# A change to a kernel

A Trainium2 kernel in raw Bass. Each change is traced through the code before it is run; then its result is given, and at the end why.

## The inputs

From the reference program:

~~~python
D_MODEL = 1024
BATCH = 1
SEQ = 512
DEPTH = 2
CTX_LEN = 256
GRID_W = 64
N_MIXERS = 2
N_HEADS = 8
HEAD_DIM = 64
V_DIM = 2 * HEAD_DIM
QK_WIDTH = N_HEADS * 2 * HEAD_DIM
V_WIDTH = N_HEADS * V_DIM
ROPE_THETA = 10000.0
ROPE_PAIRS = HEAD_DIM // 4
N_FOURIER_GROUPS = 4
FOURIER_GROUP = D_MODEL // N_FOURIER_GROUPS
D_FF = 2816
N_MOD = 9
Q_BLOCK = 128
EPS = 1e-6
N_ATTN_LAYERS = (DEPTH + N_MIXERS - 1) // N_MIXERS
N_FOURIER_LAYERS = DEPTH // N_MIXERS
DEPTH_2 = 1
NSA_HEADS = 8
NSA_KV_HEADS = 2
NSA_GROUP = NSA_HEADS // NSA_KV_HEADS
SWA_HEADS = 8
SWA_KV_HEADS = 2
SWA_GROUP = SWA_HEADS // SWA_KV_HEADS
NSA_WIDTH = NSA_HEADS * HEAD_DIM
SWA_WIDTH = SWA_HEADS * HEAD_DIM
NSA_KV_WIDTH = NSA_KV_HEADS * HEAD_DIM
SWA_KV_WIDTH = SWA_KV_HEADS * HEAD_DIM
CMP_LEN = 32
CMP_STRIDE = 16
CMP_HIDDEN = 256
SLC_LEN = 64
SLC_TOPK = 8
NSA_WINDOW = 256
SLC_QUERY_CHUNK = 64
SWA_WINDOW = 128
BAND_BLOCK = 128
N_GROUPS = 4
EXPERTS_PER_GROUP = 8
EXPERT_TOPK = 2
EXPERT_FF = 256
def setup_inputs(seed=0):
    out = dict(first_inputs(seed))
    for name, value in second_inputs(seed + 1).items():
        if name != "x":
            out[name + "_2"] = value
    return out
def setup_inputs(seed=0):
    import zlib
    import numpy as np
    out = dict(_drawn_inputs(seed))
    spreads = {}
    factors = {'attn_q_g': 4.855,
     'attn_k_g': 4.042,
     'attn_lam_q1': 3.201,
     'attn_lam_k1': 3.914,
     'attn_lam_q2': 3.43,
     'attn_lam_k2': 5.482,
     'norm_mix_g_2': 4.053,
     'cmp_pos_k_2': 6.729,
     'b_group_2': 27.456,
     'b_expert_2': 20.81,
     'norm_final_g_2': 8.048,
     'cmp_pos_v_2': 5.382,
     'sinks_2': 8.0,
     'norm_ffn_g_2': 5.878}
    for name, (base, spread) in spreads.items():
        noise = np.random.default_rng([zlib.crc32(name.encode()), seed]).standard_normal(out[name].shape)
        drawn = base * np.exp(spread * noise) if base else spread * noise
        out[name] = jnp.asarray(drawn.astype(out[name].dtype))
    for name, factor in factors.items():
        out[name] = (out[name] * factor).astype(out[name].dtype)
    return out
~~~

## The kernel

This version passes the check below. Parts that the changes do not touch are left out, as marked.

~~~python
from collections import namedtuple
from contextlib import ExitStack
import numpy as np
import concourse.bass as bass
from concourse import mybir
F32 = mybir.dt.float32
F32R = mybir.dt.float32r
ALU = mybir.AluOpType
ACT = mybir.ActivationFunctionType
AX_X = mybir.AxisListType.X
ds = bass.ds
P = 128
D = 1024
KD = D // P
NX = 512
NY = 256
NT = NX + NY
# ... lines 18 to 22 left out
CMP_BLOCKS = NX // CMP_STRIDE - CMP_LEN // CMP_STRIDE + 1
# ... lines 24 to 31 left out
HEADS = 8
HD = 64
KT = NT // P
LAMBDA_INIT = 0.2
SLOTS = 3
SLOT = 2 * KD * P
# ... lines 38 to 40 left out
        self.sem = ctx.enter_context(nc.semaphore(name))
        self.at = 0
class Ring:
    def __init__(self, ctx, nc):
        self.buf = ctx.enter_context(nc.sbuf_tensor("weights", [P, SLOTS, SLOT], F32))
# ... lines 46 to 65 left out
def build(nc, io, ctx):
    def sb(name, shape, at=ctx, dtype=F32):
# ... lines 68 to 71 left out
    ring_at = nc.sbuf_base - SLOTS * SLOT * 4
    ps = ctx.enter_context(nc.psum_tensor("ps", [P, 8, 512], F32))
# ... lines 74 to 78 left out
    mod_gain = [sb(f"mod_gain{i}", [P, 3, KD, 2 - i]) for i in range(2)]
# ... lines 80 to 91 left out
    gains2 = sb("gains2", [P, 3, KD, 1])
# ... lines 93 to 98 left out
    kc_sb = sb("kc", [P, CMP_BLOCKS])
    vc_sb = sb("vc", [CMP_BLOCKS, 2, HD])
# ... lines 101 to 110 left out
    def placed(name, at, shape, dtype=F32):
        return nc.alloc_sbuf_tensor_at(name, shape, dtype, offset=area + at)[:]
# ... lines 113 to 128 left out
    hbuf = h = big = work = rope = mod_w = cond_row = None
    def stage_buffers(tag, which=("big", "work"), own=None):
        nonlocal hbuf, h, big, work, rope, mod_w, cond_row
        own = ExitStack() if own is None else own
        if "big" in which:
            big = sb("big" + tag, [P, 16 * D], own)
            rope = sb("rope" + tag, [P, 4, NX], own)
        if "work" not in which:
            return own
        hbuf = sb("hbuf" + tag, [P, KD * NT], own)
        h = hbuf[:].rearrange("p (k n) -> p k n", k=KD)
        work = sb("work" + tag, [P, 12 * NT], own)
        mod_w = [work[:, b * 3 * D:(b + 1) * 3 * D].rearrange("p (a k) -> p a k", a=3) for b in range(2)]
        cond_row = work[:, 6 * D:8 * D].rearrange("p (c k) -> p c k", c=2)
        return own
    loaded = count("inputs_loaded")
    tables = count("tables_landed")
    proj_done = [count(f"head_product{s}") for s in range(2)]
    raw_done = [count(f"head_copied{s}") for s in range(2)]
# ... lines 148 to 166 left out
    slab_done = [count(f"slab_product{s}") for s in range(2)]
# ... lines 168 to 193 left out
    fm = {n: count(("mixer_" if n[:3] == "wo_" else "first_") + n) for n in ("scaled", "in_high", "in_low", "w_high",
        "w_low", "product", "evacuated", "head_summed", "head_swapped", "rows_rooted", "rows_ready", "head_turned",
        "head_cos", "head_ready", "head_step", "tables_ready", "v_high", "v_low", "v_product",
        "v_evacuated", "lambda_exp", "scores", "top", "exp", "differences", "turned",
        "turned_copied", "values_done", "out_copied", "out_squared", "out_summed", "out_root", "out_spread",
        "out_normed", "out_high", "out_low", "wo_high", "wo_low", "wo_product", "wo_added",
# ... lines 200 to 205 stand in the diff
        scalar.wait_ge(nm["summed"].sem, i + (nm["summed"].at + 1))
# ... lines 207 to 224 left out
    def keep_busy(pe, n, bank=4):
# ... lines 226 to 270 left out
    def steps_done(eng):
        eng.wait_ge(dve_chain.sem, dve_chain.at)
    def prefetch(sync, first, used):
        for s, src in first:
            sync.wait_ge(ring.used[s], used[s])
            sync.dma_start(ring.buf[:, s, 0:src.shape[1]], src).then_inc(ring.landed[s], 16)
    def first_gu(name, i):
        return [(s, io[name + "_gu"][i, s]) for s in range(2)]
    def open_counts(eng, counts):
        for c in counts:
            eng.sem_inc(c.sem, 1)
# ... lines 282 to 301 left out
        at = ds(tile, n)
# ... lines 303 to 323 left out
    def opening(nxt, scratch, homes, w_high, h_high, h_low, gain, shift):
# ... lines 325 to 342 left out
        opened = {"pe": turn_done + proj_done + slab_done,
                  "vector": hidden_low + act_done + added + mod_used + [mod_summed],
                  "scalar": raw_done + exp_done + turn_ev}
        for counts in opened.values():
# ... lines 347 to 357 left out
        def first_slab(sync, s):
            src = nxt[s][1]
            sync.dma_start(ring.buf[:, s, 0:src.shape[1]], src).then_inc(ring.landed[s], 16)
# ... lines 361 to 434 left out
        def scalar_part(scalar):
# ... lines 436 to 438 left out
            def high(c, k):
# ... lines 440 to 481 left out
        def vector_part(vector):
# ... lines 483 to 503 left out
            def low(c, k):
# ... lines 505 to 526 left out
            vector.reciprocal(inverse[:, 1, 0:NT // P], inverse[:, 0, 0:NT // P]).then_inc(nm["rooted"].sem, 1)
# ... lines 528 to 541 left out
        tables.at = 32
        mod_landed[0].at, mod_landed[1].at = 32, 48
        silu_done.at = 1
        loaded.at = 16
        small_landed.at = 32
        return Opening(order, sync_part, sums, before_step, before_second, scalar_part, vector_part)
    def split_ahead(eng, phases, split, item, before=None, early=False, pause=None):
# ... lines 549 to 580 left out
    def feed_forward(name, i, cols, gain, shift, gate, nxt, mod=None, opened=None, table=None):
        nonlocal mod_w, cond_row
        tag = f"_{name}_{i}"
        own = ExitStack()
        h_high, h_low = (sb(f"h_{p}{tag}", [P, KD, cols], own, F32R) for p in ("high", "low"))
# ... lines 586 to 590 left out
        a_high, a_low = (sb(f"hidden_{p}{tag}", [P, cuts[0], cols], own, F32R) for p in ("high", "low"))
        hidden_at = nc.sbuf_base - 2 * cuts[0] * cols * 4
        w_high, w_low = (sb(f"weights_{p}{tag}", [P, 2, SLOT], own, F32R) for p in ("high", "low"))
# ... lines 594 to 631 left out
        def sum_mod_turn(vector, b, u, first_u, part=sum_mod):
            n, before = MOD_TURN[mod][b], 3 * b
            c = 2 if first_u < both_until else 1
            sums = u * (per * c) + (m0 + (2 - c) * both_until * per + (before + n) * c)
            if part is sum_mod:
                sum_mod(vector, mod, b, u * per + (first_tile + before), n, u * 16 + (l0[b] + 16), sums, c)
            elif part is store_mod:
                store_mod(vector, mod, b, u * per + (first_tile + before), n, sums, c)
# ... lines 640 to 642 left out
        def gate_up(s, j, c):
# ... lines 644 to 652 stand in the diff
                    slab = w[i, ds(t * 2 + (slab0 + 2 + s), 1), :, left:right].rearrange("a p n -> (a p) n")
# ... lines 654 to 656 left out
                for j, ph in enumerate(phases):
                    kind, turns, n1, turn0 = ph[:4]
                    first = 0
                    if j == 0:
                        first = 1
                        load_slab(ph, 0, 0)
                        if table is not None:
                            sync.dma_start(table[0], table[1].rearrange("p k n -> p (k n)")).then_inc(tables.sem, 16)
                        if mod is not None:
                            sync.wait_ge(in_low.sem, j0 + KD * ns)
                            sync.dma_start(cond_row, io["cond"][:, 0:conds, :]).then_inc(small_landed.sem, 16)
                            sync.dma_start(bmod[:], io["b_mod"][mod]).then_inc(small_landed.sem, 16)
                            sync.dma_start(normg[:], io["norm_g"][mod]).then_inc(small_landed.sem, 16)
# ... lines 670 to 694 left out
            def _(pe):
# ... lines 696 to 705 left out
                def slab(ph, t, s, first):
# ... lines 707 to 749 left out
                    mm.then_inc(slab_done[s].sem, 1)
# ... lines 751 to 769 left out
                if ns == 1:
# ... lines 771 to 776 stand in the diff
                    scalar.wait_ge(slab_done[s].sem, t + (c0[s] + ph[2]))
                    scalar.activation(w_high[:, s, 0:n], ring.buf[:, s, 0:n], ACT.Copy).then_inc(high_done[s].sem, 1)
                def item(ph, t, s):
                    kind, turn0 = ph[0], ph[3]
                    if kind == "gate_up":
                        scalar.wait_ge(slab_done[s].sem, t + (c0[s] + ph[2] + 1))
# ... lines 783 to 812 left out
                                early_high(scalar, w_high, 1, k - 1, n0)
# ... lines 814 to 819 stand in the diff
                def split(ph, t, s):
                    n = ph[7][1] - ph[7][0]
                    vector.wait_ge(high_done[s].sem, t + (b0[s] + ph[2] + 1))
                    vector.tensor_tensor(w_low[:, s, 0:n], ring.buf[:, s, 0:n], w_high[:, s, 0:n].bitcast(F32),
                                         ALU.subtract).then_inc(ring.used[s], 1)
                def item(ph, t, s):
# ... lines 826 to 838 left out
                    else:
                        vector.wait_ge(slab_done[s].sem, t + (c0[s] + ph[2] + 1))
# ... lines 841 to 899 left out
        if mod is not None:
# ... lines 901 to 904 left out
        for s in range(2):
            ring.n[s] += slabs_of_slot
            high_done[s].at += slabs_of_slot
            slab_done[s].at += slabs_of_slot
# ... lines 909 to 914 stand in the diff
    def own_rows(c):
        return bones[:, c * HD:c * HD + 1].to_broadcast([P, NX])
    def advance(counts, n):
        for c in counts:
            c.at += n
    def first_mixer(nxt):
        gain, shift, gate = mod_gain[0][:, 1], chunk(0, 3), chunk(0, 5)
# ... lines 922 to 925 left out
        full = placed("first_h", 0, [P, KD, NT])
        rope = placed("rope_tables", 24 * K1, [P, 4, NX])
# ... lines 928 to 939 left out
        for name, at in homes.items():
# ... lines 941 to 960 left out
        UNITS = 4 * KT
# ... lines 962 to 971 left out
        def w_low(eng, i):
            s = i // 2 % 2
            eng.wait_ge(fm["w_high"].sem, i + 1)
            high, low = split[home_of[i]]
            if i == 3:
                eng.wait_ge(fm["w_low"].sem, 3)
            eng.tensor_tensor(low, ring.buf[:, s, i % 2 * T1:(i % 2 + 1) * T1], high.bitcast(F32), ALU.subtract)\
# ... lines 979 to 987 stand in the diff
                for i in range(2, 14):
                    s = i % 2
                    src = io["w_qk"][i] if i < 8 else io["w_v"][i - 8] if i < 12 else io["w_o"][i - 12]
                    if i < 10:
                        sync.wait_ge(fm["w_low"].sem, 2 * i - 2)
# ... lines 993 to 996 left out
            def _(pe):
                sum_squares(pe, NT)
                spread_roots(pe, NT)
                keep_busy(pe, 9)
                def weights(i):
                    pe.wait_ge(fm["w_low"].sem, i + 1)
# ... lines 1003 to 1019 left out
                def turn_head(i):
                    hd, which = i % HEADS, i // HEADS
                    pe.wait_ge(fm["rows_ready"].sem, 1 + which)
                    if i > 0:
                        pe.wait_ge(fm["head_ready"].sem, i)
# ... lines 1025 to 1065 left out
                for z in range(UNITS):
# ... lines 1067 to 1072 left out
                    else:
                        pe.wait_ge(fm["v_evacuated"].sem, z - 3)
# ... lines 1075 to 1083 left out
                    if z in BK:
# ... lines 1085 to 1090 stand in the diff
                    if last_use(i) is not None:
                        scalar.wait_ge(fm["product"].sem, last_use(i) + 1)
                    scalar.activation(split[home_of[i]][0], ring.buf[:, s, i % 2 * T1:(i % 2 + 1) * T1], ACT.Copy)\
                        .then_inc(fm["w_high"].sem, 1)
# ... lines 1095 to 1156 left out
                for z in range(UNITS):
                    scalar.wait_ge(fm["v_product"].sem, z + 1)
                    v, m = z // KT, z % KT
                    scalar.activation(V[:, m, v * 2 * P:(v + 1) * 2 * P], ps[:, z % 4, 0:2 * P], ACT.Copy)\
                        .then_inc(fm["v_evacuated"].sem, 1)
# ... lines 1162 to 1167 left out
                        v_split(2 + z // KT)
# ... lines 1169 to 1174 stand in the diff
                    hd, which = i % HEADS, i // HEADS
                    T = (Q, K)[which]
                    gpsimd.wait_ge(fm["head_swapped"].sem, i + 1)
                    gpsimd.tensor_tensor(T[:, hd, 0:NX], T[:, hd, 0:NX], rope[:, which, :], ALU.mult)\
                        .then_inc(fm["head_cos"].sem, 1)
            @block.vector
            def _(vector):
# ... lines 1182 to 1212 left out
                def finish_head(i):
# ... lines 1214 to 1216 left out
                    if i > 0:
                        vector.wait_ge(fm["head_ready"].sem, i)
# ... lines 1219 to 1230 left out
                    vector.tensor_tensor(T[:, hd, 0:NX], part, ps[:, 7, :], ALU.mult).then_inc(fm["head_ready"].sem, 1)
# ... lines 1232 to 1272 left out
                vector.wait_ge(fm["head_ready"].sem, 2 * HEADS)
# ... lines 1274 to 1278 left out
        sc = ps[:, 0:4, :].rearrange("p (c b) n -> p c (b n)", c=2)
# ... lines 1280 to 1288 stand in the diff
                    sync.dma_start(ring.buf[:, s, :], io["w_o"][i]).then_inc(ring.landed[s], 16)
                prefetch(sync, nxt, [n + 2 for n in n1])
            @block.tensor
            def _(pe):
                def scores(u):
                    hd, q = u // QT, u % QT
                    if u > 0:
                        pe.wait_ge(fm["top"].sem, 2 * u)
# ... lines 1297 to 1350 left out
                def three(m, k):
# ... lines 1352 to 1357 left out
                    if k == KD - 1:
                        mm.then_inc(fm["wo_product"].sem, 1)
# ... lines 1360 to 1373 left out
                pe.wait_ge(fm["wo_added"].sem, 6)
# ... lines 1375 to 1380 stand in the diff
                    if q == 0 and hd > 1:
                        scalar.wait_ge(fm["values_done"].sem, hd - 1)
                    scalar.activation(aT[hd % 2][:, :, q * P:(q + 1) * P], tp[:, 0:NT].rearrange("p (m n) -> p m n", m=KT),
# ... lines 1384 to 1389 left out
                def wo_split(s):
                    scalar.wait_ge(ring.landed[s % 2], 16 * (n1[s % 2] + s // 2 + 1))
                    if s >= 2:
                        scalar.wait_ge(fm["wo_product"].sem, 2 * (s - 2) + 2)
# ... lines 1394 to 1418 left out
                for m in range(KD):
                    if m == KD - 1:
                        scalar.activation(warm[:, 0:1], eps[:], ACT.Sqrt)
                    scalar.wait_ge(fm["wo_added"].sem, m + 1)
                    square_tile(scalar, m, xy[:, m, 0:NX], NX)
            @block.vector
            def _(vector):
                def output(hd):
                    vector.wait_ge(fm["values_done"].sem, hd + 1)
                    vector.tensor_copy(O[:, hd, :], ps[:, 6, :]).then_inc(fm["out_copied"].sem, 1)
                def wo_split(s):
# ... lines 1430 to 1432 left out
                def residual(m):
                    vector.wait_ge(fm["wo_product"].sem, m + 1)
# ... lines 1435 to 1497 left out
                residual(6)
                add_square(vector, 6, NX)
                residual(7)
                vector.wait_ge(fm["wo_added"].sem, KD)
        squares_taken()
        for s in range(2):
            ring.n[s] += 2
        for name, n in (("wo_high", 4), ("wo_low", 4), ("wo_product", KD), ("wo_added", KD)):
            fm[name].at += n
    feature_table = ring.buf[:, 2, 0:D]
    def fourier_mixer(nxt):
        gain, shift, gate = mod_gain[1][:, 1], chunk(1, 3), chunk(1, 5)
# ... lines 1510 to 1512 left out
        Y_high, Y_low = (placed(f"fourier_{p}", at * K1, [P, groups, TT, C], F32R) for p, at in (("high", 0), ("low", 32)))
        full = placed("fourier_input", 48 * K1, [P, KD, NX])
        cd_high, cd_low = (placed(f"dft_feature_{p}", at * K1, [P, 2, C], F32R) for p, at in (("high", 64), ("low", 68)))
        cn = placed("dft_token", 88 * K1, [P, 2 * TT, NX])
        cn_high, cn_low = (placed(f"dft_token_{p}", at * K1, [P, 2 * TT, NX], F32R) for p, at in (("high", 72), ("low", 88)))
        h_high, h_low = (placed(f"fourier_h_{p}", at * K1, [P, KD, NX], F32R) for p, at in (("high", 104), ("low", 120)))
        F_high, F_low = (placed(f"fourier_out_{p}", at * K1, [P, KD, NX], F32R) for p, at in (("high", 104), ("low", 120)))
        w_high = [nc.alloc_sbuf_tensor_at("fourier_w_high0", [P, SLOT], F32R, offset=ring_at + 2 * SLOT * 4)[:]] + \
            [placed(f"fourier_w_high{n}", 16 * (n - 1) * K1, [P, SLOT], F32R) for n in (1, 2, 3)]
        w_low = [placed("fourier_w_low0", 64 * K1, [P, SLOT], F32R)] + \
            [placed(f"fourier_w_low{n}", (16 * n - 8) * K1, [P, SLOT], F32R) for n in (1, 2, 3)]
        names = (scaled, in_high, in_low, nm["early_high"], nm["early_low"], proj_done[0], raw_done[0], raw_done[1],
                 fm["wo_high"], fm["wo_low"], fm["wo_product"], fm["wo_added"])
# ... lines 1526 to 1534 stand in the diff
                    sync.wait_ge(ring.used[n % 2], n0[n % 2] + 1)
                    sync.dma_start(ring.buf[:, n % 2, :], io["w_f"][n]).then_inc(ring.landed[n % 2], 16)
                prefetch(sync, nxt, [n + 2 for n in n0])
            @block.tensor
            def _(pe):
# ... lines 1540 to 1547 left out
                for u in range(units):
# ... lines 1549 to 1552 left out
                    if u >= 6:
                        pe.wait_ge(low.sem, b0 + u - 5)
# ... lines 1555 to 1559 left out
                for m in range(KD):
                    g, half = m // 2, m % 2 * P
                    pe.wait_ge(low.sem, b0 + max(TT * (g + 1), units + m - 5))
# ... lines 1563 to 1568 left out
                def out(m, k):
# ... lines 1570 to 1573 left out
                    if k == KD - 1:
                        mm.then_inc(fm["wo_product"].sem, 1)
                for n in range(4):
                    pe.wait_ge(fm["wo_low"].sem, k0 + n + 1)
                    pe.sem_inc(ring.used[n % 2], 1)
                    if n == 0:
                        pe.wait_ge(low.sem, b0 + units + 6)
                        for k in range(KD):
                            pe.wait_ge(low.sem, b0 + units + k + 1)
# ... lines 1583 to 1589 left out
                            out(m, k)
# ... lines 1591 to 1596 stand in the diff
                        .then_inc(in_high.sem, 1)
                def evacuate(i):
                    scalar.wait_ge(product.sem, p0 + i + 1)
                    bank = ps[:, i % 6, :]
                    if i < units:
                        scalar.activation(Y_high[:, i // TT, i % TT, :], bank, ACT.Copy).then_inc(high.sem, 1)
                    else:
                        scalar.activation(F_high[:, i - units, :], bank, ACT.Copy).then_inc(high.sem, 1)
# ... lines 1605 to 1611 left out
                scalar.activation(cd_high.rearrange("p k n -> p (k n)"), feature_table, ACT.Copy).then_inc(nm["early_high"].sem, 1)
# ... lines 1613 to 1629 left out
                for m in range(KD):
# ... lines 1631 to 1634 left out
                    scalar.wait_ge(fm["wo_added"].sem, r0 + m + 1)
# ... lines 1636 to 1641 stand in the diff
                    .then_inc(nm["early_low"].sem, 1)
# ... lines 1643 to 1648 left out
            def _(vector):
# ... lines 1650 to 1657 left out
                def evacuate(i):
                    vector.wait_ge(high.sem, a0 + i + 1)
                    bank = ps[:, i % 6, :]
                    if i < units:
                        at = (slice(None), i // TT, i % TT, slice(None))
                        vector.tensor_tensor(Y_low[at], bank, Y_high[at].bitcast(F32), ALU.subtract).then_inc(low.sem, 1)
                    else:
                        k = i - units
                        vector.tensor_tensor(F_low[:, k, :], bank, F_high[:, k, :].bitcast(F32), ALU.subtract).then_inc(low.sem, 1)
# ... lines 1667 to 1670 left out
                def residual(m):
                    vector.wait_ge(fm["wo_product"].sem, o0 + m + 1)
# ... lines 1673 to 1700 left out
        squares_taken()
        tables.at += 32
        for c, n in zip(names, (KD, KD, KD, 5, 5, units + KD, units + KD, units + KD, 4, 4, KD, KD)):
            c.at += n
        for n in range(2):
            ring.n[n] += 2
    def mixer_inputs(gain, F, G, full, split_h, split_w, V2, kcT, vc, nxt):
        TT, LP, NB, K1 = NX // P, CMP_LEN // 2, CMP_BLOCKS, 1024
        phases = [("queries", 2, 0, F[:, 0:8], HD ** -0.5, ACT.Copy), ("keys", 2, 2, F[:, 8:16], 1.0, ACT.Copy),
                  ("gates", 4, 4, G, 1.0, ACT.Sigmoid)]
        turns = 8
        h_high, h_low = split_h
        w_high, w_low = split_w
        w = io["w_in"]
        raw = ring.buf[:].rearrange("p s n -> p (s n)")[:, 0:KD * 3 * P].rearrange("p (k n) -> p k n", k=KD)
        v_low = nc.alloc_sbuf_tensor_at("value_w_low", [P, KD, 3 * P], F32R, offset=ring_at)[:]
        v_parts = [(0, 5, nc.alloc_sbuf_tensor_at("value_w_high0", [P, 5, 3 * P], F32R, offset=ring_at + 2 * SLOT * 4)[:]),
# ... lines 1718 to 1722 left out
        spare = ring.buf[:, 1, SLOT // 2:]
# ... lines 1724 to 1727 left out
        n0 = list(ring.n)
        norm_names = (scaled, in_high, in_low)
# ... lines 1730 to 1738 stand in the diff
                sync.dma_start(dist, io["dist"]).then_inc(tables.sem, 16)
                with sync.Fori(0, turns - 1) as t:
# ... lines 1741 to 1744 left out
                def hidden_weights(v):
                    sync.wait_ge(proj_done[v].sem, p0[v] + 2 * turns)
# ... lines 1747 to 1753 left out
                sync.wait_ge(proj_done[0].sem, p0[0] + 2 * turns + 7)
                prefetch(sync, nxt, [n + turns for n in n0])
            @block.tensor
            def _(pe):
# ... lines 1758 to 1760 left out
                def slab(t, s, first):
                    if not first:
                        pe.wait_ge(ring.used[s], t + (n0[s] + 1))
                    pe.wait_ge(raw_done[s].sem, t * 2 + r0[s])
                    def three(j, k):
# ... lines 1766 to 1770 left out
                        if k == KD - 1:
                            mm.then_inc(proj_done[s].sem, 1)
# ... lines 1773 to 1788 left out
                def hidden(v):
# ... lines 1790 to 1794 left out
                    mm.then_inc(proj_done[0].sem, 1)
                def values(m):
# ... lines 1797 to 1803 left out
                    mm.then_inc(proj_done[0].sem, 1)
# ... lines 1805 to 1814 left out
                for s in range(2):
                    pe.wait_ge(raw_done[s].sem, r0[s] + 2 * turns)
                pe.wait_ge(dve_chain.sem, y0 + 2)
                values(0)
                pe.wait_ge(raw_done[0].sem, r0[0] + 2 * turns + 2)
# ... lines 1820 to 1832 left out
                mm.then_inc(proj_done[0].sem, 1)
                values(2)
# ... lines 1835 to 1840 stand in the diff
                    scalar.activation(w_high[:, s, :], ring.buf[:, s, :], ACT.Copy).then_inc(high_done[s].sem, 1)
                def item(ph, t, s):
                    _, _, n1, dst, scale, func = ph
                    for j in range(2):
                        scalar.wait_ge(proj_done[s].sem, t * 2 + (p0[s] + 2 * n1 + j + 1))
                        scalar.sem_inc(room_act.sem, 1)
                        scalar.activation(dst[:, ds(t * 4 + (2 * s + j), 1), :].rearrange("p a n -> p (a n)"),
                                          ps[:, 2 * s + j, :], func, scale=scale).then_inc(raw_done[s].sem, 1)
# ... lines 1849 to 1860 left out
                def value_rows(m, product):
                    scalar.wait_ge(proj_done[0].sem, n + product)
                    scalar.activation(V2[:, m, :], ps[:, m, 0:3 * P], ACT.Copy).then_inc(raw_done[0].sem, 1)
# ... lines 1864 to 1868 left out
                for a, b, high in v_parts:
                    scalar.activation(high, raw[:, a:b, :], ACT.Copy).then_inc(high_done[0].sem, 1)
                for v in range(2):
                    scalar.wait_ge(proj_done[0].sem, n + v + 1)
                    scalar.activation(hid[0:2 * NB, v, :], ps[0:2 * NB, 5 + v, 0:CMP_HIDDEN], ACT.Silu)\
                        .then_inc(raw_done[0].sem, 1)
# ... lines 1875 to 1880 left out
                scalar.wait_ge(proj_done[0].sem, n + 5)
                scalar.activation(kcT, ps[:, 5, 0:NB], ACT.Copy).then_inc(raw_done[0].sem, 1)
                scalar.activation(vc, ps[0:NB, 6, 0:2 * HD].rearrange("p (g n) -> p g n", g=2), ACT.Copy).then_inc(raw_done[0].sem, 1)
                value_rows(2, 6)
                value_rows(3, 7)
                scalar.wait_ge(raw_done[0].sem, r + 8)
            @block.vector
            def _(vector):
# ... lines 1889 to 1905 left out
                for s in range(2):
                    vector.wait_ge(raw_done[s].sem, r0[s] + 8)
                for v in range(2):
                    for g in range(2):
                        for a in range(2):
                            half = slice(a * HD, (a + 1) * HD)
                            for e in range(2):
                                rows = F[half, 11 + 2 * v + g, e * CMP_STRIDE:e * CMP_STRIDE + NB * CMP_STRIDE]
# ... lines 1914 to 1919 left out
                for i, (a, b, high) in enumerate(v_parts):
                    vector.wait_ge(high_done[0].sem, b0[0] + turns + i + 1)
# ... lines 1922 to 1927 stand in the diff
                gpsimd.wait_ge(turn_done[0].sem, u0 + 1)
                make_alibi(gpsimd, F, 0)
# ... lines 1930 to 1936 left out
        advance(proj_done, 2 * turns)
        advance(raw_done, 2 * turns)
# ... lines 1939 to 1943 left out
        proj_done[0].at += 7
        raw_done[0].at += 8
        turn_done[0].at += 3
        turn_ev[0].at += 3
        high_done[0].at += 2
        dve_chain.at += 2
    BRANCHES = (0, 1, 2, 3)
    BACK = {1: NX // P, 2: NSA_WINDOW // P, 3: SWA_WINDOW // P}
    def branch_width(br, q):
        return CMP_BLOCKS if br == 0 else (min(q, BACK[br]) + 1) * P
    def alibi(F, t, b, br):
        spare = rope[:].rearrange("p a n -> p (a n)")[:, 12 * P:]
        odd = F[:, 11:16, :].rearrange("p k n -> p (k n)")
        near = hbuf[:, KD * NX:] if t % 2 else odd
# ... lines 1958 to 1981 left out
    def slab_low(eng, i, w_high, w_low, h0):
        s = i % 2
        eng.wait_ge(fm["wo_high"].sem, h0 + i + 1)
        eng.tensor_tensor(w_low[s], ring.buf[:, s, :], w_high[s].bitcast(F32), ALU.subtract)\
            .then_inc(fm["wo_low"].sem, 1)
    def branches(block, F, V2, kcT, vc, Oab, O_high, O_low, w_high, w_low):
        TT = NX // P
        UNITS = TT * TT
# ... lines 1990 to 2000 left out
        for u in range(UNITS):
            q = u % TT
            blocks = [(br, a) for br in (3, 1, 2) for a in range(width(br, q) // P)]
            own = [blocks[i:i + 2] for i in range(0, len(blocks), 2)]
# ... lines 2005 to 2008 left out
        for u in range(UNITS):
# ... lines 2010 to 2012 left out
        def probs(q, b, br):
            return work[:, where[q, b, br]:where[q, b, br] + width(br, q)]
# ... lines 2015 to 2019 left out
        def landing(c):
            return ring.buf[:, 2, (c % 4) * NX:(c % 4 + 1) * NX]
        def copied_chunk(eng, c):
            eng.wait_ge(bm["copied_act" if by_act[c] else "copied_vec"].sem, copied[c])
        @block.tensor
        def _(pe):
            def scores(u):
                t, q = u // TT, u % TT
                if u > 0:
                    pe.wait_ge(bm["scores_read"].sem, 8 * u)
                for br, b in ((1, 0), (1, 1), (2, 0), (2, 1), (3, 0), (0, 1), (0, 0), (3, 1)):
# ... lines 2031 to 2033 left out
                    key = kcT[half[b], :] if br == 0 else F[half[b], 7 + br, (q + 1) * P - width(br, q):(q + 1) * P]
                    pe.matmul(score_bank(q, b, br), F[half[b], t + (4 if br == 3 else 0), tok], key, start=True, stop=True)\
# ... lines 2036 to 2050 left out
            def weigh(c):
# ... lines 2052 to 2058 left out
                for br, a in blks:
                    own = [j for d in of_unit[u] for j in chunks[d][1] if (j[0] == 3) == (br == 3)]
# ... lines 2061 to 2072 left out
            for u in range(UNITS):
                if u + 2 < UNITS:
# ... lines 2075 to 2079 left out
                    if c > of_unit[u][0]:
                        weigh(c - 1)
            weigh(len(chunks) - 1)
        @block.gpsimd
        def _(gpsimd):
            make_alibi(gpsimd, F, 1)
            for u in range(UNITS):
                q = u % TT
                gpsimd.wait_ge(bm["weighted"].sem, 4 * u + 4)
                for br in (3, 0, 1, 2):
# ... lines 2090 to 2093 left out
                if u in (3, 7):
                    make_alibi(gpsimd, F, u // TT + 2)
        @block.vector
        def _(vector):
            def settled(ins, c):
                ins.then_inc(c.sem, 1)
                c.at += 1
                vector.wait_ge(c.sem, c.at)
            def bias(u):
# ... lines 2103 to 2106 left out
                for b, br, s0, s1 in ((0, 1, 1, 0), (1, 1, 0, 1), (1, 2, 0, 3), (1, 0, 0, 3), (0, 2, 4, 0), (0, 0, 4, 0),
# ... lines 2108 to 2111 left out
                    d = alibi(F, t, b, br)
# ... lines 2113 to 2145 left out
            for u in range(UNITS):
                if u + 2 < UNITS:
                    bias(u + 2)
                copy(of_unit[u][2:4])
                if u + 1 < UNITS:
                    weights(u + 1)
                copy(of_unit[u][4:])
                if u == UNITS - 3:
                    output_low(0)
                if u == UNITS - 2:
                    slab_low(vector, 0, w_high, w_low, h0)
            for t in range(1, TT):
                output_low(t)
        @block.scalar
        def _(scalar):
            def exponentials(u):
                q = u % TT
                st = stats[:, q]
                scalar.wait_ge(bm["biased"].sem, 3 * u + 3)
# ... lines 2165 to 2169 left out
            def output(u):
                t, q = u // TT, u % TT
                scalar.wait_ge(bm["values"].sem, u + 1)
                scalar.activation(Oab[:, t:2 * TT:TT, q * P:(q + 1) * P],
                                  ps[:, 5, 0:2 * P].rearrange("p (o n) -> p o n", o=2), ACT.Copy)\
                    .then_inc(bm["out_copied"].sem, 1)
            def output_high(t):
                scalar.wait_ge(bm["out_copied"].sem, TT * t + TT)
                for k in (t, t + TT):
                    scalar.activation(O_high[:, k, :], Oab[:, k, :], ACT.Copy).then_inc(in_high.sem, 1)
# ... lines 2180 to 2210 left out
    def merge_and_route(block, G, O_high, O_low, U_high, U_low, w_high, w_low):
# ... lines 2212 to 2216 left out
        wr, rb, rev, base, slot_no, before, slot_table = (dst for dst, _, _ in router_tables())
# ... lines 2218 to 2241 left out
        placed = part(NA * P).rearrange("p (c n) -> p c n", c=NA)
# ... lines 2243 to 2257 left out
        if True:
            @block.sync
            def _(sync):
                for i in range(2, 8):
                    sync.wait_ge(fm["wo_product"].sem, o0 + 2 * i - 2)
                    sync.dma_start(ring.buf[:, i % 2, :], io["w_ab"][i] if i < 4 else io["w_o2"][i - 4]).then_inc(ring.landed[i % 2], 16)
# ... lines 2264 to 2271 left out
                sync.wait_ge(fm["wo_product"].sem, o0 + 2 * KD)
# ... lines 2273 to 2282 left out
            def _(vector):
                def U_parts(m):
                    vector.wait_ge(in_high.sem, g0 + KD + m + 1)
                    vector.tensor_tensor(U_low[:, m, :], full[m % 2], U_high[:, m, :].bitcast(F32), ALU.subtract).then_inc(in_low.sem, 1)
                slab_low(vector, 1, w_high, w_low, h0)
                for m in range(KD):
                    vector.wait_ge(fm["wo_product"].sem, o0 + m + 1)
# ... lines 2290 to 2303 left out
                for m in range(KD):
                    if m % 2 == 0 and m < 6:
                        slab_low(vector, m // 2 + 5, w_high, w_low, h0)
                    vector.wait_ge(fm["wo_product"].sem, o0 + KD + m + 1)
# ... lines 2308 to 2313 left out
                def over(a, n):
                    return a.unsqueeze(2).to_broadcast([P, TT, n])
# ... lines 2316 to 2326 left out
                vector.wait_ge(proj_done[0].sem, p0 + 1)
# ... lines 2328 to 2398 left out
            def _(scalar):
                slab_high(scalar, 1, w_high, h0, n0)
                for m in range(KD):
# ... lines 2402 to 2404 left out
                    scalar.activation(U_high[:, m, :], full[m % 2], ACT.Copy).then_inc(in_high.sem, 1)
# ... lines 2406 to 2426 left out
            def _(pe):
                def choose(k):
# ... lines 2429 to 2432 left out
                    if k == KD - 1:
                        mm.then_inc(proj_done[0].sem, 1)
# ... lines 2435 to 2447 left out
                for m in range(KD):
# ... lines 2449 to 2456 left out
                    mm.then_inc(fm["wo_product"].sem, 1)
                for m in range(KD):
# ... lines 2459 to 2466 left out
                    mm.then_inc(fm["wo_product"].sem, 1)
# ... lines 2468 to 2529 left out
    def experts(block):
# ... lines 2531 to 2706 left out
    def combine(block):
# ... lines 2708 to 2761 left out
    def two(w, a=0):
# ... lines 2763 to 2800 stand in the diff
    w = w.reshape(k // P, P, m // P // per, per, P)
    return np.ascontiguousarray(w.transpose(2, 1, 3, 0, 4)).reshape(m // P // per, P, per * k)
def columns(v):
    v = v.reshape(v.shape[:-1] + (-1, P))
# ... lines 2805 to 2829 left out
    af, at = 2 * np.pi * (np.outer(f, f) % W) / W, 2 * np.pi * (np.outer(t, t) % NX) / NX
# ... lines 2831 to 2905 left out
    arrays, io = {}, {}
    for name, a in layouts({k: np.asarray(v) for k, v in inputs.items()}).items():
        arrays[f"in_{name}"] = np.ascontiguousarray(a)
        io[name] = nc.dram_tensor(f"in_{name}", a.shape, F32, kind="ExternalInput").ap()
    for name, rows in (("token_rows", NX), ("pair_rows", 2 * NX)):
        io[name] = nc.dram_tensor(name, (rows, D), F32, kind="Internal").ap()
# ... lines 2912 to 2915 left out
~~~

## The check

Each version is built for the chip and then run in the instruction-level simulator with its race detector on. The run must end, and the outputs must be finite and agree with the reference within bounds. A version can fail by a data race, a semaphore race, a deadlock, NaN or inf, wrong values, a read of memory that it has not written, or a refusal by the build. The simulator fills memory that was never written with NaN and refuses most reads of bytes that still belong to an earlier tile.

## Change 1, to the kernel above

~~~diff
--- before.py
+++ after.py
@@ -200,6 +200,12 @@
         "column", "column_step")}
     nm = {n: count("norm_" + n) for n in ("squared", "summed", "sums", "rooted", "spread", "early_high",
                                           "early_low")}
+    ended = []
+    def follows(eng, prior):
+        for c, n in prior:
+            eng.wait_ge(c.sem, n)
+    def ends_with(*counts):
+        ended[:] = [(c, c.at) for c in counts]
     def clear_squares(vector, cols):
         vector.memset(square_sum[:, 0:cols], 0.0).then_inc(nm["summed"].sem, 1)
     def square_tile(scalar, i, x, cols):
@@ -644,9 +650,11 @@
             return ps[:, 3 * s + j, :] if c == 0 else ps[:, 3 * s + 2, j * NY:(j + 1) * NY]
         def down(s, c):
             return ps[:, 3 * s + 2, :] if ns == 1 else ps[:, 3 * s + c, 0:streams[c][1]]
-        with nc.Block() as block:
+        prior = list(ended)
+        if True:
             @block.sync
             def _(sync):
+                follows(sync, prior)
                 def load_slab(ph, t, s):
                     kind, turns, n1, turn0, tiles, w, slab0, (left, right) = ph
                     sync.wait_ge(ring.used[s], t + (n0[s] + n1 + 1))
@@ -771,6 +779,7 @@
                     keep_busy(pe, 9)
             @block.scalar
             def _(scalar):
+                follows(scalar, prior)
                 def split(ph, t, s):
                     n = ph[7][1] - ph[7][0]
                     scalar.wait_ge(ring.landed[s], t * 16 + 16 * (n0[s] + ph[2] + 1))
@@ -814,6 +823,7 @@
                 split_ahead(scalar, phases, split, item, before, True)
             @block.gpsimd
             def _(gpsimd):
+                follows(gpsimd, prior)
                 early_low(gpsimd, w_high, w_low)
             @block.vector
             def _(vector):
@@ -909,6 +919,7 @@
             added[s].at += len(cuts) * dturns * ns
             for cs, n in ((silu_g, ns), (act_done, ns), (hidden_high, 1), (hidden_low, 1)):
                 cs[s].at += KF // 2 * n
+        ends_with(slab_done[1])
         own.close()
     def rows_of(i):
         return xy[:, :, i * P:(i + 1) * P]
@@ -979,9 +990,11 @@
                 .then_inc(fm["w_low"].sem, 1)
         def evacuated_before_key(t):
             return (6, 8)[t] if t < 2 else 7 + t
-        with nc.Block() as block:
+        prior = list(ended)
+        if True:
             @block.sync
             def _(sync):
+                follows(sync, prior)
                 for dst, name in ((bones[:], "bones"), (lamv[:], "lam"), (qkg[:], "qk_gain"),
                                   (subg[:, 0:1], "sub_gain"), (raw_tables, "rope"), (swapped_gain, "qk_gain_swapped")):
                     sync.dma_start(dst, io[name]).then_inc(tables.sem, 16)
@@ -1085,6 +1098,7 @@
                         turn_head(HEADS + BK[z])
             @block.scalar
             def _(scalar):
+                follows(scalar, prior)
                 def w_high(i):
                     s = i // 2 % 2
                     scalar.wait_ge(ring.landed[s], 16 * (n0[s] + i // 4 + 1))
@@ -1169,6 +1183,7 @@
                 scalar.activation(lamt[:, 2:4], lamt[:, 0:2], ACT.Exp).then_inc(fm["lambda_exp"].sem, 1)
             @block.gpsimd
             def _(gpsimd):
+                follows(gpsimd, prior)
                 for i in range(3):
                     w_low(gpsimd, i)
                 for i in range(2 * HEADS):
@@ -1280,9 +1295,11 @@
         tp = ps[:, 4:6, :].rearrange("p b n -> p (b n)")
         out_squares, out_roots = ps[:, 7, 0:tiles], total[:, 1, :]
         n1 = list(ring.n)
-        with nc.Block() as block:
+        prior = list(ended)
+        if True:
             @block.sync
             def _(sync):
+                follows(sync, prior)
                 for i in range(2, 4):
                     s = i % 2
                     sync.wait_ge(ring.used[s], n1[s] + 1)
@@ -1375,6 +1392,7 @@
                 keep_busy(pe, 9)
             @block.scalar
             def _(scalar):
+                follows(scalar, prior)
                 def evacuate(u):
                     hd, q = u // QT, u % QT
                     scalar.wait_ge(fm["turned"].sem, u + 1)
@@ -1526,9 +1544,11 @@
         z0, g0, j0, e0, l0, p0, a0, b0, h0, k0, o0, r0 = (c.at for c in names)
         t0, n0 = tables.at, list(ring.n)
         product, high, low = proj_done[0], raw_done[0], raw_done[1]
-        with nc.Block() as block:
+        prior = list(ended)
+        if True:
             @block.sync
             def _(sync):
+                follows(sync, prior)
                 sync.dma_start(gains2[:], io["gains2"]).then_inc(tables.sem, 16)
                 sync.dma_start(cn, io["dft_token"].rearrange("p c t n -> p (c t) n")).then_inc(tables.sem, 16)
                 for n in range(2, 4):
@@ -1591,6 +1611,7 @@
                 keep_busy(pe, 9)
             @block.scalar
             def _(scalar):
+                follows(scalar, prior)
                 def input_high(k):
                     scalar.wait_ge(scaled.sem, z0 + k + 1)
                     scalar.activation(h_high[:, k, :], full[:, k, :], ACT.Identity, bias=shift[:, k, 0:1])\
@@ -1636,6 +1657,7 @@
                     square_tile(scalar, m, xy[:, m, 0:NX], NX)
             @block.gpsimd
             def _(gpsimd):
+                follows(gpsimd, prior)
                 gpsimd.wait_ge(nm["early_high"].sem, e0 + 1)
                 gpsimd.tensor_tensor(cd_low.rearrange("p k n -> p (k n)"), feature_table,
                                      cd_high.rearrange("p k n -> p (k n)").bitcast(F32), ALU.subtract)\
@@ -1730,9 +1752,11 @@
         z0, h0, j0 = (c.at for c in norm_names)
         l1 = nm["early_low"].at
         p0, b0, r0 = ([c.at for c in cs] for cs in (proj_done, high_done, raw_done))
-        with nc.Block() as block:
+        prior = list(ended)
+        if True:
             @block.sync
             def _(sync):
+                follows(sync, prior)
                 for dst, name in ((pos, "cmp_pos"), (w2, "cmp_w2"), (dist_c[:], "dist_cmp"), (slopes[:], "slopes"), (sinks[:], "sinks")):
                     sync.dma_start(dst, io[name]).then_inc(tables.sem, 16)
                 sync.wait_ge(nm["sums"].sem, s0 + 1)
@@ -1835,6 +1859,7 @@
                 values(3)
             @block.scalar
             def _(scalar):
+                follows(scalar, prior)
                 def split(ph, t, s):
                     scalar.wait_ge(ring.landed[s], t * 16 + 16 * (n0[s] + ph[2] + 1))
                     scalar.wait_ge(proj_done[s].sem, t * 2 + (p0[s] + 2 * ph[2]))
@@ -1922,6 +1947,7 @@
                     vector.tensor_tensor(v_low[:, a:b, :], raw[:, a:b, :], high.bitcast(F32), ALU.subtract).then_inc(dve_chain.sem, 1)
             @block.gpsimd
             def _(gpsimd):
+                follows(gpsimd, prior)
                 early_low(gpsimd, w_high, w_low)
                 gpsimd.wait_ge(tables.sem, t0 + 6 * 16)
                 gpsimd.wait_ge(t1_done[0].sem, k0 + 16)
@@ -2763,38 +2789,39 @@
         return [(s, w[a + s]) for s in range(2)]
     def chunk(i, j):
         return mods[i][:, j * KD:(j + 1) * KD, :]
-    feed_forward("ffn1", 0, NT, mod_gain[0][:, 0], chunk(0, 0), chunk(0, 2), two(io["w_qk"]), mod=0,
-                 opened=first_gu("ffn1", 0))
-    first_mixer(first_gu("ffn2", 0))
-    feed_forward("ffn2", 0, NX, mod_gain[0][:, 2], chunk(0, 6), chunk(0, 8), first_gu("ffn1", 1), mod=1)
-    feed_forward("ffn1", 1, NX, mod_gain[1][:, 0], chunk(1, 0), chunk(1, 2), two(io["w_f"]), table=(feature_table, io["dft_feature"]))
-    fourier_mixer(first_gu("ffn2", 1))
-    feed_forward("ffn2", 1, NX, mod_gain[1][:, 2], chunk(1, 6), chunk(1, 8), two(io["w_in"]))
-    own = stage_buffers("_2", ("big",))
-    F = big[:, 0:16 * NX].rearrange("p (k n) -> p k n", k=16)
-    G = big[:, 16 * NX:32 * NX].rearrange("p (k n) -> p k n", k=16)
-    V2 = rope[:].rearrange("p a n -> p (a n)")[:, 0:12 * P].rearrange("p (t n) -> p t n", t=4)
-    split_h = [placed(f"mixer_h_{p}", at * 1024, [P, KD, NX], F32R) for p, at in (("high", 72), ("low", 88))]
-    split_w = [placed(f"mixer_w_{p}", at * 1024, [P, 2, SLOT], F32R) for p, at in (("high", 104), ("low", 120))]
-    mixer_inputs(gains2[:, 0], F, G, G[:, 0:KD], split_h, split_w, V2, kc_sb[:], vc_sb[:], two(io["w_ab"]))
-    stage_buffers("_2", ("work",), own)
-    Oab = hbuf[:, 0:KD * NX].rearrange("p (k n) -> p k n", k=KD)
-    work_at = nc.sbuf_base - 12 * NT * 4
-    hbuf_at = work_at - KD * NT * 4
-    big_at = hbuf_at - (4 * NX + 16 * D) * 4
-    def over(name, at, shape):
-        return nc.alloc_sbuf_tensor_at(name, shape, F32R, offset=at)[:]
-    O_high = over("branch_out_high", big_at, [P, KD, NX])
-    O_low = over("branch_out_low", hbuf_at, [P, KD, NX])
-    U_high = over("merged_high", big_at + 4 * D * 4, [P, KD, NX])
-    U_low = over("merged_low", work_at, [P, KD, NX])
-    w_high = [placed("merge_w_high0", 136 * 1024, [P, SLOT], F32R), over("merge_w_high1", hbuf_at + KD * NX * 4, [P, SLOT])]
-    w_low = [nc.alloc_sbuf_tensor_at(f"merge_w_low{s}", [P, SLOT], F32R, offset=ring_at + s * SLOT * 4)[:] for s in range(2)]
     with nc.Block() as block:
-        branches(block, F, V2, kc_sb[:], vc_sb[:], Oab, O_high, O_low, w_high, w_low)
-        merge_and_route(block, G, O_high, O_low, U_high, U_low, w_high, w_low)
-        experts(block)
-        combine(block)
+        feed_forward("ffn1", 0, NT, mod_gain[0][:, 0], chunk(0, 0), chunk(0, 2), two(io["w_qk"]), mod=0,
+                     opened=first_gu("ffn1", 0))
+        first_mixer(first_gu("ffn2", 0))
+        feed_forward("ffn2", 0, NX, mod_gain[0][:, 2], chunk(0, 6), chunk(0, 8), first_gu("ffn1", 1), mod=1)
+        feed_forward("ffn1", 1, NX, mod_gain[1][:, 0], chunk(1, 0), chunk(1, 2), two(io["w_f"]), table=(feature_table, io["dft_feature"]))
+        fourier_mixer(first_gu("ffn2", 1))
+        feed_forward("ffn2", 1, NX, mod_gain[1][:, 2], chunk(1, 6), chunk(1, 8), two(io["w_in"]))
+        own = stage_buffers("_2", ("big",))
+        F = big[:, 0:16 * NX].rearrange("p (k n) -> p k n", k=16)
+        G = big[:, 16 * NX:32 * NX].rearrange("p (k n) -> p k n", k=16)
+        V2 = rope[:].rearrange("p a n -> p (a n)")[:, 0:12 * P].rearrange("p (t n) -> p t n", t=4)
+        split_h = [placed(f"mixer_h_{p}", at * 1024, [P, KD, NX], F32R) for p, at in (("high", 72), ("low", 88))]
+        split_w = [placed(f"mixer_w_{p}", at * 1024, [P, 2, SLOT], F32R) for p, at in (("high", 104), ("low", 120))]
+        mixer_inputs(gains2[:, 0], F, G, G[:, 0:KD], split_h, split_w, V2, kc_sb[:], vc_sb[:], two(io["w_ab"]))
+        stage_buffers("_2", ("work",), own)
+        Oab = hbuf[:, 0:KD * NX].rearrange("p (k n) -> p k n", k=KD)
+        work_at = nc.sbuf_base - 12 * NT * 4
+        hbuf_at = work_at - KD * NT * 4
+        big_at = hbuf_at - (4 * NX + 16 * D) * 4
+        def over(name, at, shape):
+            return nc.alloc_sbuf_tensor_at(name, shape, F32R, offset=at)[:]
+        O_high = over("branch_out_high", big_at, [P, KD, NX])
+        O_low = over("branch_out_low", hbuf_at, [P, KD, NX])
+        U_high = over("merged_high", big_at + 4 * D * 4, [P, KD, NX])
+        U_low = over("merged_low", work_at, [P, KD, NX])
+        w_high = [placed("merge_w_high0", 136 * 1024, [P, SLOT], F32R), over("merge_w_high1", hbuf_at + KD * NX * 4, [P, SLOT])]
+        w_low = [nc.alloc_sbuf_tensor_at(f"merge_w_low{s}", [P, SLOT], F32R, offset=ring_at + s * SLOT * 4)[:] for s in range(2)]
+        if True:
+            branches(block, F, V2, kc_sb[:], vc_sb[:], Oab, O_high, O_low, w_high, w_low)
+            merge_and_route(block, G, O_high, O_low, U_high, U_low, w_high, w_low)
+            experts(block)
+            combine(block)
     own.close()
 def slabs(w, per):
     k, m = w.shape
~~~

### Trace

1. Hunks in order.
   - `ended`, `follows` and `ends_with` are new. They hold a list of (count, value) pairs and emit waits on them.
   - In `feed_forward`, `with nc.Block() as block` becomes `prior = list(ended)` and `if True:`. `follows` is added on sync, scalar and gpsimd, and `ends_with(slab_done[1])` runs before `own.close()`.
   - `first_mixer`, first stage: the block is removed, with `follows` on the same three engines.
   - `first_mixer`, attention stage: the block is removed, with `follows` on sync and scalar.
   - `fourier_mixer` and `mixer_inputs`: the block is removed, with `follows` on three engines.
   - Bottom: a single `nc.Block()` now holds every stage from the first feed-forward to `combine`.
   - No tile, shape or bank is changed. The tensor and vector bodies gain nothing.

2. What leaves with the blocks. Each stage used to be its own `nc.Block()`, so a stage boundary separated all five engines. Now each engine runs on from one stage into the next, held only by semaphores. The Trainium skill's architecture page says the engines run in parallel and synchronise only through semaphores. Every boundary therefore needs a wait that carries it.

3. What value does `follows` wait for? `ends_with` runs after `slab_done[s].at += slabs_of_slot`, so the pair is (slab_done[1], total so far).
   - The only printed call is in `feed_forward`. After `first_mixer`, `ended` still holds the ffn1 value.
   - ffn2 layer 0 therefore waits for a count that was met long before, and the attention stage likewise.
   - The value is reachable, since PE posts it with `mm.then_inc(slab_done[s].sem, 1)` in the stage before. No deadlock comes from these waits, and a wait for a lower value is simply true.

4. Feed-forward into a mixer, sync queue. `fourier_mixer` starts `dma_start(cn, ...)` into the 88K region. That region may be operand space PE was reading in ffn1.
   - `follows(sync, prior)` stands ahead of it and requires the last slot-1 product.
   - The skill's tensor page says matmuls complete in program order. If slot 1 holds PE's last slab (the loop is left out), every earlier matmul has finished reading.
   - That is the purpose of the new line, and at this boundary it does the job on the printed lines.

5. `first_mixer` into ffn2 layer 0, where `prior` is stale.
   - Scalar ends the mixer with `scalar.wait_ge(fm["wo_added"].sem, m + 1)` for m = 0..7. So all 8 output products are done before it writes new `w_high`.
   - Sync loads slabs behind `ring.used` and loads `cond_row` behind `in_low`.
   - Vector ends with `wait_ge(fm["wo_added"].sem, KD)`.
   - The stale pair costs nothing on these lines.

6. `first_mixer`'s first stage into its attention stage: are Q and K complete when PE starts scores?
   - `turn_head(i)` waits `head_ready` >= i, so PE has seen 15 after i = 15. Head 0 (i = 0 and 8) is complete.
   - The last key, i = 15, is used at hd = 7. By then PE has waited for `top` at 2u, and vector issues its attention work behind its own `vector.wait_ge(fm["head_ready"].sem, 2 * HEADS)`. Assuming `top` is vector's, Q and K are ordered.

7. Same boundary, the PSUM banks. `UNITS = 4 * KT` with NT = 768 and KT = 6 gives 24 value units.
   - Scalar reads them with `scalar.activation(V[...], ps[:, z % 4, 0:2 * P], ACT.Copy)` after `v_product` >= z + 1, and posts `v_evacuated`.
   - PE's guard in the loop is `pe.wait_ge(fm["v_evacuated"].sem, z - 3)`.
   - Trip z = 4 waits 1, so unit 0 has left bank 0. Middle trip z = 12 waits 9, so unit 8 has left bank 0. Last trip z = 23 waits 20, so units 0 to 19 are out.
   - Nothing in that guard covers units 20, 21, 22 and 23, held in banks 0, 1, 2 and 3.

8. What does PE do after z = 23? The tensor body ends with that loop, whose last printed statement is `if z in BK: ... turn_head(HEADS + BK[z])`. With no block end there, PE proceeds to the attention stage.
   - `sc = ps[:, 0:4, :].rearrange("p (c b) n -> p c (b n)", c=2)` puts the two score maps on banks 0-1 and 2-3.
   - `scores(u)` waits only `if u > 0: pe.wait_ge(fm["top"].sem, 2 * u)`. For u = 0 the printed guard emits no wait.
   - `top` at 2u for the previous unit implies two maps per unit, so u = 0 writes across banks 0 to 3.

9. Could another semaphore order those evacuations before u = 0?
   - `rows_ready` and `head_ready` pass through scalar work on heads. `evacuated_before_key(t)` gives 6, 8 and then 7 + t, at most 14 for t = 7. As named, a key's guard carries scalar through about 14 head evacuations; it does not count the 24 value units.
   - `follows` is not called on PE, and its pair predates this stage anyway.
   - Scalar's FIFO orders later scalar work after its copies. PE's first scores wait for no such later work on the printed lines.
   - The rest of `scores` (1297 to 1350) and PE's driver lines are left out. The diff adds nothing there.

10. Consequence. Unit 23's product posts `v_product` = 24, and only then may scalar read bank 3. PE is free at that same moment to write scores in banks 0 to 3. This is a PE write against a ScalarE read of one bank and quadrant. The skill's PSUM page calls that `PSUM_COLLISION`, with no arbitration by the hardware. Overwriting unit 23 early could also put wrong values into V, but the unordered pair exists first and on every schedule.

11. `mixer_inputs` into `branches`, briefly. PE's `scores(0)` reads `kcT` as `key` when br == 0.
    - Scalar writes it with `scalar.activation(kcT, ps[:, 5, 0:NB], ACT.Copy)` after `proj_done` n + 5. PE meanwhile runs `values(2)` and `values(3)` and goes on.
    - Scalar's closing `scalar.wait_ge(raw_done[0].sem, r + 8)` holds scalar only. `if u > 0` again spares the first unit. Lines 2031 to 2033 are left out.
    - A second unordered pair is likely here.

12. Same boundary, gpsimd. `make_alibi(gpsimd, F, 1)` now follows the previous stage directly. For odd t it targets `hbuf[:, KD * NX:]`.
    - `big` is 64 KiB and `rope` 8 KiB, so `hbuf` starts at 72 KiB and this part spans 88 to 96 KiB if `area` is the stage base. `mixer_h_low` sits at 88.
    - The last printed gpsimd wait is `turn_done[0]` at u0 + 1, before all the value products are known to be done. The body of `make_alibi` is left out, so this stays a possibility.

13. Legality and space. The new operations are semaphore waits, legal on every engine, and no allocation grows. Reopening `@block.sync` several times inside one block is already how `branches` to `combine` work.

14. Weighing. The semaphore values are reachable, so a hang is unlikely. The earliest fault is the tensor engine's first scores writing banks 0 to 3 while scalar's evacuations of units 20 to 23 are not ordered before them. The `kcT` read is another likely one. The forecast is a data race. The main doubt is a wait in the omitted tensor lines.

Verdict before the run: it fails with a data race (chance of passing: 22 in 100).

### Result

The version failed with a data race.

~~~text
PsumBankConflict: PSUM bank conflict (core 0): PE WRITE(ps) and the earlier Activation READ(ps) both use PSUM bank 0, partitions 0-31, and nothing orders them: the earlier instruction is Activation instruction #277 and engine PE is only synchronized with Activation instructions through #276.
Prior Instruction I-5923 : ACT Activation wait:S[first_v_product]>=21 out=[dt.float32@V_4246_set+2816:[[6144, 128], [1, 256]]] in=[dt.float32@ps_set:[[4096, 128], [1, 256]], 0, 1, 0] func=ActivationFunctionType.Copy  update:S[first_v_evacuated]++1
Current Instruction I-6317 :  PE Matmult out=[dt.float32@ps_set:[[4096, 128], [1, 512]]] in=[dt.float32@K_4250_set:[[6144, 64], [1, 512]], dt.float32@Q_4249_set:[[4096, 64], [1, 128]]] start_tensor_calc=True stop_tensor_calc=True tile_size=(64, 128) tile_position=(0, 0) 
~~~

## Trying a fix

Steps 7 to 10 found it. `V+2816` is 2 * 1024 + 3 * 256, so m = 2 and v = 3: unit z = 20, bank 0, matching `first_v_product>=21`. PE Matmult I-6317 writes that bank; PE knows Activation only through #276. Steps 11 and 12 name likely siblings, mended too.

~~~diff
--- before.py
+++ after.py
@@ -1308,4 +1308,5 @@
             @block.tensor
             def _(pe):
+                pe.wait_ge(fm["v_evacuated"].sem, 4 * KT)
                 def scores(u):
                     hd, q = u // QT, u % QT
@@ -2050,4 +2051,5 @@
         @block.tensor
         def _(pe):
+            pe.wait_ge(raw_done[0].sem, raw_done[0].at)
             def scores(u):
                 t, q = u // TT, u % TT
@@ -2109,4 +2111,5 @@
         @block.gpsimd
         def _(gpsimd):
+            gpsimd.wait_ge(raw_done[0].sem, raw_done[0].at)
             make_alibi(gpsimd, F, 1)
             for u in range(UNITS):
~~~

PE waits for all 24 evacuations before the first scores, which also frees banks 1 to 3. At `branches`, `raw_done[0].at` equals the value after the eight closing copies, the last of which follows product 7, so `kcT`, `V2` and the reused `hbuf` bytes are settled. Scalar posts both counts without needing PE's next stage, so no deadlock is expected. The main risk is another hidden boundary race in left-out lines, on vector or scalar. Chance of passing: 66 in 100.

The patched version passed the check.

The run confirms that the wait for `4 * KT` = 24 evacuations orders PE behind scalar; the patched version was not run on a chip. This cures the printed fault and keeps the single block. It gives up any start of PE's first scores beside the last evacuations. The two `raw_done[0]` waits in `branches` rest partly on left-out lines, and no run tested either alone, so their need is not proven.

## Why change 1 failed

The deciding rule is on the Trainium skill's PSUM page: a TensorE write and a ScalarE read on one bank and quadrant must be ordered. Before the change, the `nc.Block()` boundary between the two stages of `first_mixer` protected these lines.

That page says the hardware does not arbitrate and colliding reads return wrong data, so a chip is exposed too (not run).

The trace in hindsight. The forecast was right, by the right cause. Steps 7 and 8 decided it.

Step 2 is false in "Each stage used to be its own `nc.Block()`": `branches`, `merge_and_route`, `experts` and `combine` already shared one.

The result settles step 9's doubt: no omitted line ordered PE behind unit 20. Step 4 (slot 1 last), step 6 (`top` on vector) and step 9 (keys) leaned on left-out lines.

The second faults of steps 11 (likely) and 12 (possible) are not settled by the runs. The failing report names the first conflict only, and the patched version adds a `raw_done[0]` wait on PE and on gpsimd in `branches` together with the first repair.

To carry over. When a block boundary between two stages is removed, compare each engine's last wait on a rotating PSUM bank with the number of units evacuated, then check whether the next stage's first, unguarded trip touches those banks from another engine.
